# A change to a kernel

A Trainium2 kernel in raw Bass. Each change is traced through the code before it is run; then its result is given, and at the end why.

## The inputs

From the reference program:

~~~python
D_MODEL = 1024
BATCH = 1
SEQ = 512
DEPTH = 2
HEAD_DIM = 64
GROUP_HEADS = 4
GROUP_WIDTH = GROUP_HEADS * HEAD_DIM
N_GROUPS = 4
D_MIX = N_GROUPS * GROUP_WIDTH
NSA_HEADS = GROUP_HEADS
GDN_HEADS = GROUP_HEADS
MLSTM_HEADS = GROUP_HEADS
CMP_STRIDE = 16
CMP_BLOCK = 2 * CMP_STRIDE
CMP_HIDDEN = 256
SLC_BLOCK = 64
N_SLC = 16
N_LOCAL_SLC = 2
WINDOW = 512
Q_BLOCK = 128
FORCE = 1e6
N_BUCKETS = 32
MAX_DISTANCE = 128
SC_WIDTH = 3
GDN_CONV = 4
GDN_CHUNK = 64
MLSTM_CHUNK = 64
D_FF = 2816
N_SUBLAYERS = 3
EPS = 1e-6
D_IN = sum(s for _, s in IN_LAYOUT)
D_MIX_2 = D_MODEL
D_SGU = D_MIX_2 // 2
SGU_GROUPS = 4
SGU_GROUP_DIM = D_SGU // SGU_GROUPS
CHUNK = 128
D_ATTN = D_MIX_2 - D_SGU
N_HEADS = 4
HEAD_DIM_2 = D_ATTN // N_HEADS // 2
V_HEAD_DIM = 2 * HEAD_DIM_2
ROT_DIM = HEAD_DIM_2 // 4
ROPE_THETA = 500000.0
CONV_WIDTH = 3
D_IN_2 = 2 * D_SGU + 3 * D_ATTN
_first_inputs = second_inputs
_narrow_inputs = second_inputs
_drawn_inputs = setup_inputs
def setup_inputs(seed=0):
    out = dict(first_inputs(seed))
    for name, value in second_inputs(seed + 1).items():
        if name != "x":
            out[name + "_2"] = value
    return out
def setup_inputs(seed=0):
    import zlib
    import numpy as np
    out = dict(_drawn_inputs(seed))
    spreads = {}
    factors = {'q_norm_g': 8.0,
     'k_norm_g': 8.0,
     'gdn_norm_g': 8.0,
     'mlstm_norm_g': 8.0,
     'mix_norm_g': 2.828,
     'lambda_q1_2': 4.917,
     'lambda_k1_2': 3.483}
    for name, (base, spread) in spreads.items():
        noise = np.random.default_rng([zlib.crc32(name.encode()), seed]).standard_normal(out[name].shape)
        drawn = base * np.exp(spread * noise) if base else spread * noise
        out[name] = jnp.asarray(drawn.astype(out[name].dtype))
    for name, factor in factors.items():
        out[name] = (out[name] * factor).astype(out[name].dtype)
    return out
~~~

## The kernel

This version passes the check below. Parts that the changes do not touch are left out, as marked.

~~~python
from contextlib import ExitStack
import numpy as np
import concourse.bass as bass
from concourse import mybir
F32 = mybir.dt.float32
F32R = mybir.dt.float32r
I32 = mybir.dt.int32
ALU = mybir.AluOpType
ACT = mybir.ActivationFunctionType
AX = mybir.AxisListType
P = 128
T = 512
# ... lines 13 to 15 left out
L = 2
# ... lines 17 to 32 left out
ADA_DN2 = 28
ADA_END = 36
# ... lines 35 to 41 stand in the diff
U_OUTC = U_OUT + KT
U_UP2 = U_OUTC + 2
U_DN2 = U_UP2 + 4
# ... lines 45 to 51 stand in the diff
C_MIXB = C_GDW + 24
C_MIXA = C_MIXB + 2
# ... lines 54 to 84 left out
PA_Q, PA_KS, PA_KW, PA_KC, PA_VC, PA_VSW, PS, PB_B, PB_C, PB_X = 0, 2, 3, 4, 5, 6, 7, 8, 10, 12
PC_Q, PC_K, PC_V, PC_Z, PD_Q, PD_K, PD_V, PD_O = 14, 16, 18, 20, 22, 24, 26, 28
# ... lines 87 to 89 left out
HD = 64
NB = 32
NCB = 31
MASKED = -1e30
Y_EARLY = (PA_Q, PA_Q + 1, PB_B, PB_B + 1, PD_O, PD_O + 1)
Y_HIGH = (PA_VSW, PB_C, PB_X, PB_X + 1, PC_V, PC_V + 1)
# ... lines 96 to 98 left out
A_BANK = (4, 6)
TURN_BANK = (0, 1, 4, 5)
# ... lines 101 to 112 stand in the diff
SPLIT_K = 6
def position(d):
    return d if d < 12 else 2 * d - 11 if d < 20 else d + C_UNITS
UNIT = {position(d): d for d in range(N_IN)}
# ... lines 117 to 126 left out
def landed(tile):
    return ORDER.index(tile) + 1
def places():
    at = {}
    def put(p, q, *step):
        at.setdefault((p, q), []).append(step)
# ... lines 133 to 144 left out
        p, q = (6, 7, 8, 9, 10, 11, 13, 15)[u // 2], 1 + 2 * (u % 2)
        put(p, q, "d", u)
# ... lines 147 to 175 stand in the diff
    put(28, 0, "hid_exp")
    put(28, 2, "hid_gate")
# ... lines 178 to 187 left out
    put(33, 3, "c_add", 0)
# ... lines 189 to 195 stand in the diff
          QQ + 3, QK_ + 3, QA + 3, QU, QU + 1, QU + 2, QU + 3)
def landed2(tile):
    return ORDER2.index(tile) + 1
def places2():
    at = {}
    def put(p, q, *step):
        at.setdefault((p, q), []).append(step)
# ... lines 203 to 212 left out
    for c, (p, q) in enumerate(((5, 1), (6, 1), (8, 0), (9, 1), (11, 1), (12, 1), (14, 3), (15, 1))):
# ... lines 214 to 241 left out
HALVES = (slice(0, W2), slice(W2, T))
MS_BANK = (6, 5)
# ... lines 244 to 255 stand in the diff
    "c_xu": 20, "c_zp": 24, "c_pu": 24, "c_u": 2, "c_uc": 2, "c_w": 2, "c_wc": 2, "c_wp": 3, "c_vn": 8,
    "c_o": 4, "c_od": 4, "c_sp": 3, "c_st": 12, "a_x2": 10, "a_x2h": 2, "a_x2l": 2, "a_v": 15,
    "a_v6": 1, "a_yc": 4, "a_exp": 4, "a_cmp": 9, "a_cv": 8,
    "a_s": 32, "a_l": 32, "a_nm": 8, "a_e": 32, "a_t": 32,
# ... lines 260 to 262 left out
SECOND_COUNTS = {"w_in0": 704, "w_in1": 704, "w_hi": 88, "w_lo": 88, "w_used": 88, "sil": 22, "g_mul": 22, "g_hi": 22,
    "g_lo": 22, "x_new": 16, "ada_in0": 16, "ada_in1": 16, "mod_set": 1, "pool": 26, "sumsq": 2, "ms": 4,
    "ln": 12, "rstd": 4, "last_sq": 4, "hf": 32, "h_hi": 32, "h_lo": 32, "pm": 20, "conv_silu": 8, "b_pool": 1,
    "b_cv": 3, "b_ss": 1, "b_rs": 1, "n_sq": 4, "n_ss": 4, "n_rs": 4, "n_out": 4, "d_vt": 4, "d_vd": 4,
    "o_sq": 4, "o_v": 12, "o_rs": 4, "o_t": 4, "c_kt": 8, "c_v1": 8, "c_vt": 4, "c_a": 4, "c_v2": 8, "c_qd": 8,
    "c_z": 44, "c_xu": 88, "c_u": 4, "c_uc": 4, "c_w": 4, "a_v": 32, "a_cv": 16, "a_s": 32, "a_l": 32,
# ... lines 269 to 396 left out
def build(nc, a, out):
    ctx = ExitStack()
    with ctx:
# ... lines 400 to 434 left out
        sumsq = place("sumsq", [P, T])
        sqt = place("sqt", [P, T])
        rstd = place("rstd", [P, T])
        xn = place("xn", [P, 2, T])
        hf = place("hf", [P, 2, T])
        o_misc = top[0]
        sil = place("sil", [P, T])
        gf = place("gf", [P, T])
        cst = place("cst", [P, X_END])
        pars = [place(f"par{i}", [P, max(C_END1, E_END)]) for i in range(2)]
        par = pars[0]
# ... lines 446 to 457 left out
        pm = place("pm", [P, 2 * FT, T], at=o_g)
# ... lines 459 to 504 left out
        cv = xn
        smt = rstd
        AR = sil
        MR = gf
        NM = [pm[:, PB_B + h, :] for h in range(H)]
        VD = pmv("VD", 34, [P, TT, H, HD + 1])
        WD = pmv("WD", 36.25, [P, 2, P])
        WT_ = pmv("WTm", 36.75, [P, 2, T])
# ... lines 513 to 519 stand in the diff
        OQ = htv("OQ", 10, [P, TT, H * HD])
        def st(h, j, i0, i1):
# ... lines 522 to 526 left out
        XX = [pmv(f"XX{h}", PD_Q + h, [P, TT, P]) for h in range(H)]
# ... lines 528 to 535 left out
        VTM = [pmv(f"VTM{i}", PA_KS + i, [P, TT, P]) for i in range(2)]
        EGP = [pmv(f"EGP{i}", PA_KC + i, [P, T]) for i in range(2)]
# ... lines 538 to 572 left out
        ANG = hf[:, 0, :]
# ... lines 574 to 612 left out
        S = Names()
        layer_sems = []
        names = {}
        def sem(name, layered=True):
            s = ctx.enter_context(nc.semaphore(name))
            if layered:
                layer_sems.append(s)
                names[s.num] = name
            return s
        S.const_in = sem("const_in", False)
        S.x_in = sem("x_in", False)
        S.x_turned = sem("x_turned", False)
        S.x_copied = sem("x_copied", False)
        S.tab_in = sem("tab_in", False)
        S.tab_set = sem("tab_set", False)
        S.bias_ps = sem("bias_ps", False)
        S.bias_sb = sem("bias_sb", False)
        S.bias_out = sem("bias_out", False)
        S.skew_in = sem("skew_in", False)
        S.bm_ps = sem("bm_ps", False)
        S.bm_set = sem("bm_set", False)
        S.cb_set = sem("cb_set", False)
        S.fin = sem("fin", False)
        S.stored = sem("stored", False)
        S.pos_in = sem("pos_in", False)
        S.trig_v = sem("trig_v", False)
        S.trig_a = sem("trig_a", False)
        S.flat = sem("flat", False)
        S.cond = sem("cond", False)
        S.sq0 = sem("sq0")
        S.sq0_used = sem("sq0_used", False)
        S.ada0_done = sem("ada0_done", False)
        S.w_in0 = sem("w_in0")
        S.w_in1 = sem("w_in1")
        S.w_hi = sem("w_hi")
        S.w_lo = sem("w_lo")
        S.w_used = sem("w_used")
        S.sil = sem("sil")
        S.g_mul = sem("g_mul")
        S.g_hi = sem("g_hi")
        S.g_lo = sem("g_lo")
        S.x_new = sem("x_new")
        S.x_mid = sem("x_mid")
        S.x_part = sem("x_part")
        S.r_in0 = sem("r_in0")
        S.r_in1 = sem("r_in1")
        S.r_in = [S.r_in0, S.r_in1]
        S.q_sum = sem("q_sum")
        S.q_hi = sem("q_hi")
        S.q_lo = sem("q_lo")
        S.q_p = sem("q_p")
        S.q_c = sem("q_c")
        S.q_v = sem("q_v")
        S.q_s = sem("q_s")
        S.t_s = sem("t_s")
        S.t_hi = sem("t_hi")
        S.t_lo = sem("t_lo")
        S.t_d = sem("t_d")
        S.c_zero = sem("c_zero")
        S.o_used = sem("o_used")
        S.x_half = sem("x_half")
        S.par_in = sem("par_in", False)
        S.ada_in0 = sem("ada_in0")
        S.ada_in1 = sem("ada_in1")
        S.ada_in2 = sem("ada_in2")
        S.ada_in3 = sem("ada_in3")
        S.ada_sum = sem("ada_sum")
        S.ada_done = sem("ada_done")
        S.mod_set = sem("mod_set")
        S.pool = sem("pool")
        S.sumsq = sem("sumsq")
        S.ms = sem("ms")
        S.ln = sem("ln")
        S.rstd = sem("rstd")
        S.last_sq = sem("last_sq")
        S.half_ps = sem("half_ps")
        S.hf = sem("hf")
        S.h_hi = sem("h_hi")
        S.h_lo = sem("h_lo")
        S.mixc_in0 = sem("mixc_in0")
        S.mixc_in1 = sem("mixc_in1")
        S.mixc_in2 = sem("mixc_in2")
        S.mixc_in3 = sem("mixc_in3")
        S.pm = sem("pm")
        S.cv = sem("cv")
        S.conv_silu = sem("conv_silu")
        S.g_sig = sem("g_sig")
        S.sm_v = sem("sm_v")
        S.sm_a = sem("sm_a")
        S.ar_ps = sem("ar_ps")
        S.colp = sem("colp")
        S.b_pool = sem("b_pool")
        S.b_cv = sem("b_cv")
        S.b_ss = sem("b_ss")
        S.b_rs = sem("b_rs")
        S.n_sq = sem("n_sq")
        S.n_ss = sem("n_ss")
        S.n_rs = sem("n_rs")
        S.n_out = sem("n_out")
        S.d_nmp = sem("d_nmp")
        S.d_nm = sem("d_nm")
        S.d_vt = sem("d_vt")
        S.d_vd = sem("d_vd")
        S.d_one = sem("d_one")
        S.d_s = sem("d_s")
        S.d_wd = sem("d_wd")
        S.d_wt = sem("d_wt")
        S.d_nd = sem("d_nd")
        S.d_post = sem("d_post")
        S.d_sv = sem("d_sv")
        S.o_sq = sem("o_sq")
        S.o_v = sem("o_v")
        S.o_rs = sem("o_rs")
        S.o_t = sem("o_t")
        S.c_kt = sem("c_kt")
        S.c_v1 = sem("c_v1")
        S.c_vt = sem("c_vt")
        S.c_a = sem("c_a")
        S.c_bp = sem("c_bp")
        S.c_gp = sem("c_gp")
        S.c_grp = sem("c_grp")
        S.c_v2 = sem("c_v2")
        S.c_kk = sem("c_kk")
        S.c_kq = sem("c_kq")
        S.c_qd = sem("c_qd")
        S.c_xt = sem("c_xt")
        S.c_nk = sem("c_nk")
        S.c_z = sem("c_z")
        S.c_zc = sem("c_zc")
        S.c_xz = sem("c_xz")
        S.c_xu = sem("c_xu")
        S.c_zp = sem("c_zp")
        S.c_pu = sem("c_pu")
        S.c_u = sem("c_u")
        S.c_uc = sem("c_uc")
        S.c_w = sem("c_w")
        S.c_wc = sem("c_wc")
        S.c_wp = sem("c_wp")
        S.c_vn = sem("c_vn")
        S.c_o = sem("c_o")
        S.c_od = sem("c_od")
        S.c_sp = sem("c_sp")
        S.c_st = sem("c_st")
        S.a_x2 = sem("a_x2")
        S.a_x2h = sem("a_x2h")
        S.a_x2l = sem("a_x2l")
        S.a_v = sem("a_v")
        S.a_v6 = sem("a_v6")
        S.a_yc = sem("a_yc")
        S.a_exp = sem("a_exp")
        S.a_cmp = sem("a_cmp")
        S.a_cv = sem("a_cv")
        S.a_s = sem("a_s")
        S.a_l = sem("a_l")
        S.a_nm = sem("a_nm")
        S.a_e = sem("a_e")
        S.a_t = sem("a_t")
        S.a_tc = sem("a_tc")
        S.a_pv = sem("a_pv")
        S.a_yv = sem("a_yv")
        S.y_hi = sem("y_hi")
        S.y_lo = sem("y_lo")
        S.w_in = [S.w_in0, S.w_in1]
        S.ws_in = S.ada_in0
        S.bs_in = S.ada_in1
        S.ws_set = S.b_pool
        S.lam_v = S.b_cv
        S.lam_ps = S.b_ss
        S.lam_e = S.b_rs
        S.gelu = S.conv_silu
        S.rot_ps = S.c_kt
        S.rot_cos = S.c_qd
        S.rot_sin = S.c_v1
        S.rot_x = S.c_v2
        S.va_t = S.d_vt
        S.va_sb = S.d_vd
        S.vg_t = S.c_vt
        S.vg_sb = S.c_a
        S.mixed = S.c_u
        S.mix_b = S.c_uc
        S.mix_y = S.c_w
        S.s_ps = S.a_s
        S.s_max = S.a_l
        S.s_neg = S.a_nm
        S.s_exp = S.a_e
        S.s_small = S.a_v
        S.s_diff = S.a_cv
        S.s_t = S.a_t
        S.s_tsb = S.a_tc
        S.s_val = S.a_pv
        S.s_y = S.a_yv
        S.f_tap = S.c_z
        S.f_conv = S.c_xu
        S.ada_in = [S.ada_in0, S.ada_in1, S.ada_in2, S.ada_in3]
        S.ada0_in = S.ada_in
# ... lines 808 to 810 left out
        def begin(l):
            nonlocal par
            par = pars[l % 2]
            for s in layer_sems:
                base[s.num] = ADA_START.get(names[s.num], 0) + min(l, L) * FIRST_COUNTS.get(names[s.num], 0) + max(l - L, 0) * SECOND_COUNTS.get(names[s.num], 0)
        def at(s, n):
            return base[s.num] + n
# ... lines 818 to 970 left out
        def _(act):
# ... lines 972 to 1171 left out
            def inverse_roots(ns):
                for n in ns:
                    act.wait_ge(S.n_ss, at(S.n_ss, n + 1))
                    o = bank[NORM_BANK[n]]
                    act.activation(o[:, :], o[:, :], ACT.Ln, bias=eps64 if HEAD_NORMS[n][2] else eps,
                                   scale=HEAD_NORMS[n][1]).then_inc(S.ln, 1)
                    logs[0] += 1
                act.wait_ge(S.ln, at(S.ln, logs[0]))
                for n in ns:
                    o = bank[NORM_BANK[n]]
                    act.activation(o[:, :], o[:, :], ACT.Exp, scale=-0.5).then_inc(S.n_rs, 1)
# ... lines 1183 to 1211 left out
            def step(name, *k):
                r = slice(R_F, R_F + 8)
                if name == "gates":
                    act.activation(sma[r, :], par[r, C_SMA:C_SMA + 1], ACT.Exp).then_inc(S.sm_a, 1)
# ... lines 1216 to 1219 left out
                elif name == "decay":
                    for p in (slice(0, 12), slice(R_BE, R_BE + 4)):
                        act.activation(pm[p, PS, :], pm[p, PS, :], ACT.Sigmoid).then_inc(S.g_sig, 1)
                    log_exp()
                elif name == "d_scales":
                    for h in range(H):
                        act.wait_ge(S.d_nmp, at(S.d_nmp, h + 1))
                        act.activation(NM[h], bank[SCALE_BANK[h]][:, :], ACT.Copy, scale=-1.0).then_inc(S.d_nm, 1)
# ... lines 1228 to 1231 left out
                elif name == "blocks":
                    act.wait_ge(S.a_x2, at(S.a_x2, 5 * k[0] + 5))
# ... lines 1234 to 1236 left out
                elif name == "d_gate":
                    act.wait_ge(S.pm, at(S.pm, landed(PD_O + 1)))
# ... lines 1239 to 1247 left out
                elif name == "silu":
                    for i in range(k[0], k[0] + 2):
                        act.wait_ge(S.cv, at(S.cv, 4 * (i + 1)))
                        act.activation(pm[:, PC_Q + CONVS[i], :], cv[:, i % 2, :], ACT.Silu).then_inc(S.conv_silu, 1)
# ... lines 1252 to 1267 left out
            def mixers_in():
                hi_in(3, KT)
                steps(1, 3)
                for p in range(2, N_MIX):
                    for q in range(4):
# ... lines 1273 to 1279 stand in the diff
                    act.activation(VTM[p][:, :, :], bank[2 + p][:, :].rearrange("p (t c) -> p t c", t=TT),
# ... lines 1281 to 1292 left out
                act.wait_ge(S.pm, at(S.pm, N_IN))
# ... lines 1294 to 1299 left out
                for k in range(1, 7):
# ... lines 1301 to 1317 left out
                    elif k == 4:
                        act.wait_ge(S.n_out, at(S.n_out, len(HEAD_NORMS) + 2))
# ... lines 1320 to 1357 left out
            for k in range(KT):
# ... lines 1359 to 1364 left out
                else:
                    mm.then_inc(S.last_sq, 2)
# ... lines 1367 to 1547 left out
        def _(dve):
# ... lines 1549 to 1752 left out
            def lo_seam(u, i):
                dve.wait_ge(S.w_hi, at(S.w_hi, u + i + 1))
                high, low = W3[SEAM_W[i]]
                dve.tensor_tensor(low[:, 0:KT, :], wR[i % 2][:, 0:KT, :], high[:, 0:KT, :].bitcast(F32),
                                  ALU.subtract).then_inc(S.w_lo, 1)
# ... lines 1758 to 1797 left out
            def norm(n, sub, u, last=None, wide=None):
                def full(e, k):
                    return hf[:, k % 2, HALVES[e]] if wide is None else HB[e][k // TT][:, k % TT, :]
                def high(e, k):
                    c = HALVES[e]
                    dve.scalar_tensor_tensor(full(e, k), xT[:, k, c], modA[:, sub * KT + k:sub * KT + k + 1], rstd[:, c],
                                             ALU.mult, ALU.mult).then_inc(S.hf, 1)
                def low(e, k):
                    c = HALVES[e]
                    dve.wait_ge(S.h_hi, at(S.h_hi, 2 * KT * n + KT * e + k + 1))
                    dve.scalar_tensor_tensor(hL[:, k, c], full(e, k), mod[:, 3 * sub * KT + k:3 * sub * KT + k + 1],
                                             hH[:, k, c].bitcast(F32), ALU.add, ALU.subtract).then_inc(S.h_lo, 1)
# ... lines 1810 to 1812 left out
                for e in range(2):
                    dve.wait_ge(S.rstd, at(S.rstd, 2 * n + e + 1))
                    high(e, 0)
                    high(e, 1)
                    for k in range(KT):
# ... lines 1818 to 1820 left out
                        if k + 2 < KT:
                            if wide is None:
                                dve.wait_ge(S.h_lo, at(S.h_lo, 2 * KT * n + KT * e + k + 1))
# ... lines 1824 to 1826 left out
            def conv(dst, src, wcol, taps, sem, n, d):
                if d == 0:
                    dve.tensor_scalar(dst, src, col(wcol + taps - 1), None, ALU.mult).then_inc(sem, 1)
                else:
                    dve.wait_ge(sem, at(sem, n + d))
                    dve.scalar_tensor_tensor(dst[:, d:], src[:, 0:T - d], col(wcol + taps - 1 - d), dst[:, d:],
                                             ALU.mult, ALU.add).then_inc(sem, 1)
            def blocks(j):
# ... lines 1835 to 1847 stand in the diff
                dve.tensor_tensor(X2HL[j][:, :, 32:64], X2[:, :, :], X2HL[j][:, :, 0:32].bitcast(F32),
                                  ALU.subtract).then_inc(S.a_x2l, 1)
            def norm_out(n):
                tile = HEAD_NORMS[n][0]
                dve.wait_ge(S.n_rs, at(S.n_rs, n + 1))
                y = pm[:, tile, :]
# ... lines 1854 to 1859 stand in the diff
            def hid():
# ... lines 1861 to 1863 left out
                dve.tensor_copy(HIC[:, :], HID[:, :, NCB]).then_inc(S.a_v, 1)
# ... lines 1865 to 2007 left out
            def step(name, *k):
# ... lines 2009 to 2023 left out
                elif name == "d_values":
                    for p in range(2):
                        dve.wait_ge(S.d_vt, at(S.d_vt, p + 1))
                        dve.tensor_copy(VD[:, :, 2 * p:2 * p + 2, 0:HD],
                                        bank[2 + p][:, :].rearrange("p (t h d) -> p t h d", t=TT, h=2)).then_inc(S.d_vd, 1)
# ... lines 2029 to 2062 left out
                elif name == "conv":
                    i, d = k
                    j = CONVS[i]
                    if d == 0:
                        dve.wait_ge(S.pm, at(S.pm, landed(PC_Q + j)))
                        if i >= 2:
                            dve.wait_ge(S.conv_silu, at(S.conv_silu, i - 1))
# ... lines 2070 to 2095 left out
            def mixers_in():
                def keep(d):
                    dve.wait_ge(S.w_used, at(S.w_used, U_IN + position(d) + 1))
                    t = ORDER[d]
                    dve.tensor_scalar(pm[:, t, :], bank[2 if d == 2 else d % 2][:, :], par[:, C_BIN + t:C_BIN + t + 1], None,
# ... lines 2101 to 2105 left out
                for p in range(2, N_MIX):
                    for q in range(4):
                        if q == 3 and p in UNIT:
                            keep(UNIT[p])
                        if q == split_at(p):
                            lo_in(p + 2, KT if p + 2 < N_MIX else NE)
# ... lines 2112 to 2118 stand in the diff
                for p in range(2):
                    dve.wait_ge(S.c_kt, at(S.c_kt, p + 1))
                    dve.tensor_copy(KTM[p][:, :, :], v4(p)).then_inc(S.c_v1, 1)
                for p in range(2):
                    dve.wait_ge(S.c_bp, at(S.c_bp, p + 1))
                    dve.wait_ge(S.c_vt, at(S.c_vt, 2))
                    dve.tensor_tensor(KBT[p][:, :], pm[:, PC_K + p, :], bank[4 + p][:, :], ALU.mult).then_inc(S.c_v1, 1)
# ... lines 2126 to 2130 left out
                def cols(h):
                    return slice(h % 2 * HD, (h % 2 + 1) * HD)
# ... lines 2133 to 2169 left out
                for p in range(2):
                    for h in (2 * p, 2 * p + 1):
                        keys(h)
                    if p == 0:
                        dve.wait_ge(S.mixc_in0, at(S.mixc_in0, 16))
# ... lines 2175 to 2356 left out
            def rotations(part):
# ... lines 2358 to 2369 left out
                elif part == 1:
# ... lines 2371 to 2373 left out
                    for turn in range(3):
                        src = r if turn else ANG
# ... lines 2376 to 2539 left out
            def up2(ubase, next_tiles):
                def taps(i, half, b):
# ... lines 2542 to 2547 left out
                def turn(i, tiles, b=0):
# ... lines 2549 to 2559 left out
                    dve.wait_ge(S.sil, at(S.sil, i + 1))
                    dve.tensor_tensor(gf[:, :], xn[:, 1, :], sil[:, :], ALU.mult).then_inc(S.g_mul, 1)
                    if later(i) and not first:
                        lo(ubase + 2 * i + 3, tiles, 1)
                    dve.wait_ge(S.g_mul, at(S.g_mul, i + 1))
                    dve.tensor_copy(gH[:, i, :], gf[:, :]).then_inc(S.g_hi, 1)
                    dve.wait_ge(S.g_hi, at(S.g_hi, i + 1))
                    dve.tensor_tensor(gL[:, i, :], gf[:, :], gH[:, i, :].bitcast(F32), ALU.subtract).then_inc(S.g_lo, 1)
# ... lines 2568 to 2588 left out
            dve.tensor_scalar(XG[KT - 1][:, :], xT[:, KT - 1, :], e_fin[:, KT - 1:KT], None, ALU.mult).then_inc(S.h_hi, 1)
            dve.wait_ge(S.rstd, at(S.rstd, 1))
# ... lines 2591 to 2595 left out
        def _(pool):
            def square_sum(xbase, n, gain=None):
                c = (2 * KT - 3) * n
                for m in range(KT - 1):
# ... lines 2600 to 2602 left out
                    if m:
                        pool.wait_ge(S.pool, at(S.pool, c + 2 * m))
                        pool.tensor_tensor(sumsq[:, :], sumsq[:, :], rstd[:, :], ALU.add).then_inc(S.pool, 1)
                        pool.wait_ge(S.pool, at(S.pool, c + 2 * m + 1))
                    if gain is not None:
                        pool.tensor_scalar(XG[m][:, :], xT[:, m, :], gain[:, m:m + 1], None, ALU.mult).then_inc(S.hf, 1)
                pool.sem_inc(S.sumsq, 1)
            def late_square_sum():
                for m in range(1, KT - 2):
# ... lines 2612 to 2614 left out
                    sq = rstd[:, :] if m % 2 else hf[:, 0, :]
                    pool.tensor_tensor(sumsq[:, :], sumsq[:, :], sq, ALU.add).then_inc(S.pool, 1)
                pool.wait_ge(S.pool, at(S.pool, 2 * (2 * KT - 3) + KT - 3))
                pool.sem_inc(S.sumsq, 1)
# ... lines 2619 to 2625 stand in the diff
                        pool.wait_ge(S.n_ss, at(S.n_ss, n - 1))
# ... lines 2627 to 2635 stand in the diff
                for j in range(2):
                    y = pm[:, PB_C + j, :]
                    pool.tensor_tensor(y, y, pm[:, PB_X + j, :], ALU.mult).then_inc(S.b_pool, 1)
                pool.wait_ge(S.pm, at(S.pm, landed(PB_B + 1)))
# ... lines 2640 to 2683 left out
            def ffn(f, n, ubase, udn, between=None):
# ... lines 2685 to 2698 left out
                pool.wait_ge(S.h_lo, at(S.h_lo, h0 + KT))
# ... lines 2700 to 2709 left out
                pool.wait_ge(S.w_lo, at(S.w_lo, ubase + 4))
                for i in range(4):
                    sums(2, i)
                for q0, q1 in ((2, Q_A - 1), (Q_A, NQ - 1)):
                    if q0 > 2:
                        pool.wait_ge(S.w_lo, at(S.w_lo, udn + KT - 1))
                        for i in range(2):
                            sums(q0, i)
                        pool.wait_ge(S.w_lo, at(S.w_lo, udn + KT))
# ... lines 2719 to 2769 left out
        def _(pe):
# ... lines 2771 to 2869 left out
                def half(o, w, k0, start):
                    wh, wl = w
                    for k in range(TT):
                        r = k0 + k
                        pe.matmul(o, wh[:, k, :], hH[:, r, :], start=start and k == 0, stop=False)
                        pe.matmul(o, wl[:, k, :], hH[:, r, :], start=False, stop=False)
                        mm = pe.matmul(o, wh[:, k, :], hL[:, r, :], start=False, stop=not start and k == TT - 1)
                    return mm
# ... lines 2878 to 2996 left out
            def mean_square(n, e, late=False):
# ... lines 2998 to 3008 left out
                if e == 0:
                    pe.wait_ge(S.last_sq, at(S.last_sq, 2 * n + 1))
                pe.matmul(o, ones, sqt[:, c], start=False, stop=True).then_inc(S.ms, 1)
# ... lines 3012 to 3034 left out
            def head_sum(n):
                pe.wait_ge(S.n_sq, at(S.n_sq, n + 1))
                for e in range(2):
                    mm = pe.matmul(bank[NORM_BANK[n]][half(e), :], heads[half(e), half(e)], NSQ[n][half(e), :], start=True, stop=True)
                mm.then_inc(S.n_ss, 1)
            def turn_tiles(b, src, sem):
# ... lines 3041 to 3047 left out
            def half(h):
                return slice(h % 2 * HD, (h % 2 + 1) * HD)
            def numden(h):
                pe.wait_ge(S.d_sv, at(S.d_sv, 2 * TT * (h // 2 + 1) - 1 + h % 2))
                if h == 0:
                    pe.wait_ge(S.d_nm, at(S.d_nm, 2))
                    pe.wait_ge(S.d_vd, at(S.d_vd, 2))
# ... lines 3055 to 3062 left out
            def scores_d(u):
# ... lines 3064 to 3066 left out
                if u == 0:
                    pe.wait_ge(S.sm_v, at(S.sm_v, n_cols(1)))
                    pe.wait_ge(S.d_nm, at(S.d_nm, H))
                if j == 0:
                    pe.wait_ge(S.pm, at(S.pm, landed(PD_Q + h // 2)))
                if u:
                    pe.wait_ge(S.d_sv, at(S.d_sv, u))
                for e in range(2):
                    pe.matmul(bank[6 + e][:, j * P:], pm[half(e), PD_K + h // 2, j * P:(j + 1) * P],
                              pm[half(e), PD_Q + h // 2, j * P:], start=True, stop=True).then_inc(S.d_s, 1)
# ... lines 3077 to 3089 left out
            def attention_a(n, h):
                i, b = n // 2, n % 2
                u = 4 * n + h
                if h == 0 and n >= 2:
# ... lines 3094 to 3106 stand in the diff
                    if u >= 2:
                        pe.wait_ge(S.a_tc, at(S.a_tc, u - 1))
# ... lines 3109 to 3113 left out
            def step(name, *k):
                if name == "d_values":
                    pe.wait_ge(S.pm, at(S.pm, landed(PD_V + 1)))
                    for p in range(2):
                        turn_tiles(2 + p, lambda t: pm[:, PD_V + p, t * P:(t + 1) * P], S.d_vt)
                elif name == "d_running":
                    pe.wait_ge(S.g_sig, at(S.g_sig, 2))
                    pe.wait_ge(S.sm_v, at(S.sm_v, 5))
                    pe.matmul(bank[7][0:4, :], cst[:, X_SA:X_SA + 4], pm[:, PS, :], start=True, stop=True).then_inc(S.ar_ps, 1)
# ... lines 3123 to 3129 left out
                elif name == "d_scales":
                    pe.wait_ge(S.d_vd, at(S.d_vd, 2))
                    for h in range(H):
                        pe.matmul(bank[SCALE_BANK[h]][:, :], bc(ident[0:4, h:h + 1], [4, P]), MR[0:4, :], start=True,
                                  stop=True).then_inc(S.d_nmp, 1)
# ... lines 3135 to 3138 left out
                elif name == "norm":
                    n, = k
                    if n == 0:
                        pe.wait_ge(S.d_nm, at(S.d_nm, H))
                    else:
                        pe.wait_ge(S.n_out, at(S.n_out, n))
                    head_sum(n)
# ... lines 3146 to 3152 stand in the diff
                    attention_a(*k)
                elif name == "hid_turn":
# ... lines 3155 to 3159 left out
                elif name == "keys":
                    pe.wait_ge(S.a_v, at(S.a_v, n_a_hid(1)))
                    pe.wait_ge(S.mixc_in2, at(S.mixc_in2, 16))
                    pe.wait_ge(S.mixc_in3, at(S.mixc_in3, 16))
# ... lines 3164 to 3196 left out
            def mixers_in():
# ... lines 3198 to 3201 left out
                for p in range(3, N_MIX):
                    pe.wait_ge(S.w_lo, at(S.w_lo, U_IN + p + 1))
# ... lines 3204 to 3213 left out
                        compress((p - 12) // 2)
                        steps(p, 3)
# ... lines 3216 to 3222 stand in the diff
                pe.wait_ge(S.a_l, at(S.a_l, 8 * H))
                for p in range(2):
                    turn_tiles(2 + p, lambda t: pm[:, PC_V + p, t * P:(t + 1) * P], S.c_vt)
                pe.wait_ge(S.a_yv, at(S.a_yv, n_a_y(TT - 1)))
                pe.wait_ge(S.a_yc, at(S.a_yc, 3))
                for p in range(2):
                    r = R_BE + 2 * p
                    for e in range(2):
# ... lines 3231 to 3237 stand in the diff
                pe.wait_ge(S.c_a, at(S.c_a, n_c_vtc(2)))
                for h in range(H):
# ... lines 3240 to 3246 stand in the diff
                            mm = pe.matmul(bank[b0 + e][:, t * P:(t + 1) * P],
                                           pm[half(e), PC_K + p, t * P:(t + 1) * P], r[half(e), t * P:(t + 1) * P],
# ... lines 3249 to 3255 left out
                by_key(0, KQ_BANK[0], pm[:, PC_Q, :], S.c_kq)
# ... lines 3257 to 3271 left out
                def square(k, h, last):
# ... lines 3273 to 3281 left out
                    if k == 2 and h == 1:
                        pe.wait_ge(S.n_out, at(S.n_out, len(HEAD_NORMS) + 2))
# ... lines 3284 to 3637 left out
            pe.wait_ge(S.hf, at(S.hf, KT - 1))
# ... lines 3639 to 3642 left out
            pe.wait_ge(S.sumsq, at(S.sumsq, 1))
            pe.wait_ge(S.last_sq, at(S.last_sq, 2))
# ... lines 3645 to 3648 left out
            mm.then_inc(S.ms, 1)
            for t in (0, 1, 3):
                turn_x(t, 1, TT, KT - 1, False)
            pe.wait_ge(S.h_hi, at(S.h_hi, 1))
            for t in (0, 1):
                turn_x(t, 1, KT - 1, KT, True)
            pe.wait_ge(S.ln, at(S.ln, 1))
# ... lines 3656 to 3686 left out
    for src in np.flatnonzero(d < ROT):
# ... lines 3688 to 3706 left out
SPLIT = (("a_q", 256), ("a_k_cmp", 64), ("a_v_cmp", 64), ("a_k_slc", 64), ("a_v_slc", 64), ("a_k_win", 64), ("a_v_win", 64),
         ("a_gate", 12), ("b_b", 256), ("b_c", 256), ("b_x", 256), ("c_q", 256), ("c_k", 256), ("c_v", 256), ("c_beta", 4),
         ("c_alpha", 4), ("c_z", 256), ("d_q", 256), ("d_k", 256), ("d_v", 256), ("d_i", 4), ("d_f", 4), ("d_o", 256))
def project_columns():
    at, o = {}, 0
    for n, w in SPLIT:
        at[n] = np.arange(o, o + w)
        o += w
    pad = o
    s = np.full(P, pad)
# ... lines 3717 to 3724 stand in the diff
    f = lambda n: np.asarray(inputs[n])
    r = constants()
# ... lines 3727 to 3731 left out
    order = project_columns()
    w_in = np.concatenate([f("w_in"), z(L, D, 1)], axis=2)[:, :, order]
    b_in = np.concatenate([f("b_in"), z(L, 1)], axis=1)[:, order]
# ... lines 3735 to 3750 left out
    half = lambda w: w.reshape(L, 2, P, HD).transpose(0, 2, 1, 3)
# ... lines 3752 to 3758 left out
    taps = lambda v: v.reshape(L, v.shape[1], -1, P).transpose(0, 3, 2, 1).reshape(L, P, -1)
# ... lines 3760 to 3794 left out
~~~

## The check

Each version is built for the chip and then run in the instruction-level simulator with its race detector on. The run must end, and the outputs must be finite and agree with the reference within bounds. A version can fail by a data race, a semaphore race, a deadlock, NaN or inf, wrong values, a read of memory that it has not written, or a refusal by the build. The simulator fills memory that was never written with NaN and refuses most reads of bytes that still belong to an earlier tile.

## Change 1, to the kernel above

~~~diff
--- before.py
+++ after.py
@@ -35,7 +35,7 @@
 U_UP1 = 0
 U_DN1 = U_UP1 + 4
 U_IN = U_DN1 + 2 * KT
-N_IN = 30
+N_IN = 28
 C_UNITS = 8
 N_MIX = N_IN + C_UNITS
 U_OUT = U_IN + N_MIX
@@ -45,7 +45,8 @@
 C_NORM = 0
 C_ADAB = C_NORM + 3 * KT
 C_BIN = C_ADAB + NMOD
-C_QG = C_BIN + N_IN
+N_COL = 30
+C_QG = C_BIN + N_COL
 C_KG = C_QG + 1
 C_SCW = C_KG + 1
 C_GDW = C_SCW + 6
@@ -101,12 +102,13 @@
 KQ_BANK = (6, 7, 2, 3)
 PARTS = {"turned": (0, 6), "first_state": (6, 12), "u1": (12, 15), "s1": (15, 18), "u2": (18, 21), "s2": (21, 24),
          "u3": (24, 30), "last": (30, 42), "normed": (42, 48)}
-HEAD_NORMS = ((PA_Q, 1.0, 1), (PA_Q + 1, 1.0, 1), (PA_KS, 1.0 / HD, 0), (PA_KW, 1.0 / HD, 0),
+HEAD_NORMS = ((PA_Q, 1.0, 1), (PA_Q + 1, 1.0, 1), (PA_KS, 1.0 / HD, 0),
               (PC_K, 1.0, 0), (PC_K + 1, 1.0, 0), (PC_Q, 64.0, 1), (PC_Q + 1, 64.0, 1))
-NORM_BANK = (4, 4, 4, 4, 0, 1, 6, 7)
+NORM_BANK = (4, 4, 4, 0, 1, 6, 7)
+N_A = 3
 SCALE_BANK = (2, 3, 4, 7)
-ORDER = (PS, PD_V, PD_V + 1, PD_K, PD_Q, PD_K + 1, PD_Q + 1, PA_KC, PA_VC, PD_O, PD_O + 1,
-         PA_Q, PA_Q + 1, PA_KS, PA_KW, PA_VSW, PC_K, PC_K + 1, PC_V, PC_V + 1, PC_Q, PC_Q + 1,
+ORDER = (PS, PD_V, PD_V + 1, PD_K, PD_Q, PD_K + 1, PD_Q + 1, PA_KC, PD_O, PD_O + 1,
+         PA_Q, PA_Q + 1, PA_KS, PA_VSW, PC_K, PC_K + 1, PC_V, PC_V + 1, PC_Q, PC_Q + 1,
          PB_X, PB_X + 1, PB_C, PB_C + 1, PB_B, PB_B + 1, PC_Z, PC_Z + 1)
 CONVS = (2, 3, 4, 5, 0, 1)
 SEAM_W = (2, 0, 1, 2)
@@ -147,29 +149,29 @@
     for h, a, b in ((0, (9, 3), (10, 0)), (1, (10, 2), (11, 0)), (2, (15, 3), (16, 3)), (3, (17, 1), (17, 3))):
         put(*a, "d_sum", h)
         put(*b, "d_div", h)
-    for n, a, b in ((0, (13, 0), (13, 2)), (1, (15, 0), (15, 2)), (2, (17, 0), (17, 2)), (3, (19, 0), (19, 2))):
+    for n, a, b in ((0, (13, 0), (13, 2)), (1, (15, 0), (15, 2)), (2, (17, 0), (17, 2))):
         put(*a, "norm", n)
         put(*b, "norm_out", n)
     put(18, 3, "d_reduce")
     put(19, 0, "d_scale")
     put(19, 3, "d_turn")
     put(20, 0, "d_out")
-    put(20, 3, "a_values")
-    put(21, 0, "a_values_copy")
+    put(19, 1, "a_values")
+    put(19, 2, "a_values_copy")
     for a in range(4 * 9):
-        if a < 16:
-            p, q = (21, 23, 25, 27)[a // 4], a % 4
+        if a < 20:
+            p, q = (20 + 2 * (a // 5), 3) if a % 5 == 0 else (21 + 2 * (a // 5), a % 5 - 1)
         else:
-            p, q = 28 + (a - 16) // 2, 1 + 2 * (a % 2)
+            p, q = 28 + (a - 20) // 2, 1 + 2 * (a % 2)
         put(p, q, "a", a // 4, a % 4)
-    for i, taps in enumerate((((23, 0), (23, 1), (23, 2), (23, 3)), ((25, 0), (25, 1), (25, 2), (25, 3)),
-                              ((27, 0), (27, 1), (27, 2), (27, 3)), ((28, 0), (28, 1), (28, 2), (28, 3)),
-                              ((29, 1), (29, 2), (29, 3), (30, 0)), ((30, 1), (30, 2), (30, 3), (31, 0)))):
+    for i, taps in enumerate((((18, 1), (18, 2), (19, 1), (19, 3)), ((20, 1), (20, 2), (21, 1), (21, 3)),
+                              ((22, 1), (22, 2), (23, 1), (23, 3)), ((24, 1), (24, 2), (25, 1), (25, 3)),
+                              ((26, 1), (26, 2), (27, 1), (27, 3)), ((28, 0), (28, 2), (29, 0), (29, 2)))):
         for d, (p, q) in enumerate(taps):
             put(p, q, "conv", i, d)
-    put(26, 3, "silu", 0)
-    put(29, 0, "silu", 2)
-    put(31, 1, "silu", 4)
+    put(22, 1, "silu", 0)
+    put(26, 1, "silu", 2)
+    put(30, 0, "silu", 4)
     put(27, 0, "hid_copy")
     put(27, 2, "hid_turn")
     put(27, 3, "hid")
@@ -189,7 +191,7 @@
     put(34, 1, "c_out", 1)
     for j in range(2):
         for d in range(3):
-            put(35 + j, d, "b_conv", j, d)
+            put(33 + j, d, "b_conv", j, d)
     return at
 PLACE = places()
 ORDER2 = (QV, QV + 1, QV + 2, QV + 3, QQ, QK_, QA, QQ + 1, QK_ + 1, QA + 1, QQ + 2, QK_ + 2, QA + 2,
@@ -244,12 +246,12 @@
 LAST_BANK = ((0, 1), (4, 5), (6, 7), (2, 3))
 SUMS = slice(3 * P, 3 * P + TT)
 ADA_PARTS = ((0, 4), (4, 8), (8, 14), (14, 16))
-FIRST_COUNTS = {"w_in0": 704, "w_in1": 704, "w_hi": 88, "w_lo": 88, "w_used": 88, "sil": 4, "g_mul": 4, "g_hi": 44,
+FIRST_COUNTS = {"w_in0": 688, "w_in1": 688, "w_hi": 86, "w_lo": 86, "w_used": 86, "sil": 4, "g_mul": 4, "g_hi": 44,
     "g_lo": 44, "x_new": 24, "x_mid": 16, "ada_in0": 480, "ada_in1": 480, "ada_in2": 96, "ada_in3": 96, "ada_sum": 72,
-    "ada_done": 36, "mod_set": 10, "pool": 31, "sumsq": 3, "ms": 6, "ln": 19, "rstd": 6, "last_sq": 6, "hf": 48,
-    "h_hi": 48, "h_lo": 48, "mixc_in0": 16, "mixc_in1": 16, "mixc_in2": 16, "mixc_in3": 16, "pm": 30, "cv": 24,
+    "ada_done": 36, "mod_set": 10, "pool": 31, "sumsq": 3, "ms": 6, "ln": 18, "rstd": 6, "last_sq": 6, "hf": 48,
+    "h_hi": 48, "h_lo": 48, "mixc_in0": 16, "mixc_in1": 16, "mixc_in2": 16, "mixc_in3": 16, "pm": 28, "cv": 24,
     "conv_silu": 6, "g_sig": 2, "sm_v": 9, "sm_a": 5, "ar_ps": 1, "colp": 1, "b_pool": 6, "b_cv": 6, "b_ss": 1,
-    "b_rs": 1, "n_sq": 8, "n_ss": 8, "n_rs": 8, "n_out": 10, "d_nmp": 4, "d_nm": 4, "d_vt": 2, "d_vd": 2,
+    "b_rs": 1, "n_sq": 7, "n_ss": 7, "n_rs": 7, "n_out": 9, "d_nmp": 4, "d_nm": 4, "d_vt": 2, "d_vd": 2,
     "d_one": 1, "d_s": 16, "d_wd": 16, "d_wt": 28, "d_nd": 4, "d_post": 16, "d_sv": 16, "o_sq": 3, "o_v": 12,
     "o_rs": 3, "o_t": 6, "c_kt": 2, "c_v1": 16, "c_vt": 2, "c_a": 24, "c_bp": 2, "c_gp": 2, "c_grp": 4,
     "c_v2": 20, "c_kk": 4, "c_kq": 4, "c_qd": 3, "c_xt": 4, "c_nk": 20, "c_z": 24, "c_zc": 24, "c_xz": 20,
@@ -513,7 +515,7 @@
         ST_ = [pmv(f"STm{i}", 38.75 + 2.5 * i, [P, TT * (TT + 1) // 2 * P]) for i in range(2)]
         ODD = pmv("ODD", PB_X, [P, TT, H * HD])
         OQD = pmv("OQD", 38.75, [P, TT, H * HD])
-        NSQ = [hf[:, 0, :], hf[:, 1, :], hf[:, 0, :], hf[:, 1, :], hf[:, 0, :], hf[:, 1, :], sil[:, :], gf[:, :]]
+        NSQ = [hf[:, 0, :], hf[:, 1, :], hf[:, 0, :], hf[:, 0, :], hf[:, 1, :], sil[:, :], gf[:, :]]
         YH = [pmv(f"YH{i}", t, [P, T], F32R) for i, t in enumerate(Y_HIGH)]
         YL = [pmv(f"YL{i}", t, [P, T], F32R) for i, t in enumerate(Y_EARLY)]
         OD = htv("OD", 8, [P, TT, H * HD])
@@ -1273,7 +1275,7 @@
                         if q == split_at(p):
                             hi_in(p + 2, KT if p + 2 < N_MIX else NE)
                         steps(p, q)
-                inverse_roots(range(4, 8))
+                inverse_roots(range(N_A, len(HEAD_NORMS)))
             def mix_c():
                 for p in range(2):
                     act.wait_ge(S.c_vt, at(S.c_vt, p + 1))
@@ -1835,13 +1837,13 @@
                 if j:
                     dve.wait_ge(S.a_x2h, at(S.a_x2h, j))
                     dve.wait_ge(S.a_x2l, at(S.a_x2l, j))
-                dve.wait_ge(S.pm, at(S.pm, landed(PA_KC + j)))
-                src = pm[:, PA_KC + j, :].rearrange("p (n s e) -> p n s e", s=8, e=2)
+                dve.wait_ge(S.pm, at(S.pm, landed(PA_KC)))
+                src = pm[j * HD:(j + 1) * HD, PA_KC, :].rearrange("p (n s e) -> p n s e", s=8, e=2)
                 for e in range(2):
                     r = slice(e * HD, (e + 1) * HD)
                     for g in range(2):
                         dve.tensor_copy(X2[r, 8 * g:8 * g + 8, 0:NCB],
-                                        src[r, g:g + NCB, :, e].rearrange("p n s -> p s n")).then_inc(S.a_x2, 1)
+                                        src[:, g:g + NCB, :, e].rearrange("p n s -> p s n")).then_inc(S.a_x2, 1)
                 dve.tensor_copy(X2[:, :, NCB], col(C_POS, 16)).then_inc(S.a_x2, 1)
             def blocks_lo(j):
                 dve.wait_ge(S.a_x2h, at(S.a_x2h, j + 1))
@@ -1854,6 +1856,10 @@
                 o = bank[NORM_BANK[n]]
                 if tile < PS:
                     g = C_QG if tile < PA_KS else C_KG
+                    if tile == PA_KS:
+                        for to, src in ((slice(HD, P), slice(0, HD)), (slice(0, HD), slice(HD, P))):
+                            dve.scalar_tensor_tensor(pm[to, PA_KW, :], y[src, :], par[src, g:g + 1], o[src, :],
+                                                     ALU.mult, ALU.mult)
                     dve.scalar_tensor_tensor(y, y, col(g), o[:, :], ALU.mult, ALU.mult).then_inc(S.n_out, 1)
                 else:
                     dve.tensor_tensor(y, y, o[:, :], ALU.mult).then_inc(S.n_out, 1)
@@ -2112,7 +2118,7 @@
                         steps(p, q)
                 combine(TT - 1)
                 compressed_add(1)
-                for n in range(4, 8):
+                for n in range(N_A, len(HEAD_NORMS)):
                     norm_out(n)
             def mix_c():
                 v4 = lambda b: bank[b][:, :].rearrange("p (t c) -> p t c", t=TT)
@@ -2619,7 +2625,7 @@
             def mixers_in():
                 pool.wait_ge(S.pm, at(S.pm, 1))
                 pool.memset(VD[:, :, :, HD:HD + 1], 1.0).then_inc(S.d_one, 1)
-                for n in range(4):
+                for n in range(N_A):
                     tile = HEAD_NORMS[n][0]
                     pool.wait_ge(S.pm, at(S.pm, landed(tile)))
                     if n >= 2:
@@ -2627,9 +2633,9 @@
                     pool.tensor_tensor(NSQ[n], pm[:, tile, :], pm[:, tile, :], ALU.mult).then_inc(S.n_sq, 1)
                 pool.wait_ge(S.d_post, at(S.d_post, n_d_od(H)))
                 pool.tensor_tensor(OQD[:, :, :], ODD[:, :, :], ODD[:, :, :], ALU.mult).then_inc(S.o_sq, 1)
-                pool.wait_ge(S.n_ss, at(S.n_ss, 4))
-                for n in range(4, 8):
-                    pool.wait_ge(S.conv_silu, at(S.conv_silu, 2 if n < 6 else 6))
+                pool.wait_ge(S.n_ss, at(S.n_ss, N_A))
+                for n in range(N_A, len(HEAD_NORMS)):
+                    pool.wait_ge(S.conv_silu, at(S.conv_silu, 2 if n < N_A + 2 else 6))
                     tile = HEAD_NORMS[n][0]
                     pool.tensor_tensor(NSQ[n], pm[:, tile, :], pm[:, tile, :], ALU.mult).then_inc(S.n_sq, 1)
                 pool.wait_ge(S.pm, at(S.pm, landed(PB_C + 1)))
@@ -3094,13 +3100,13 @@
                     values_a(n - 2, H - 1)
                 if n < 2 * TT and h % 2 == 0:
                     if u == 0:
-                        pe.wait_ge(S.n_out, at(S.n_out, 4))
+                        pe.wait_ge(S.n_out, at(S.n_out, N_A))
                         pe.wait_ge(S.o_v, at(S.o_v, n_o_y(2)))
                     else:
                         pe.wait_ge(S.a_l, at(S.a_l, u))
                     for e in range(2):
                         pe.matmul(bank[2 + e][:, 0:(i + 1) * P], pm[half(e), PA_Q + h // 2, i * P:(i + 1) * P],
-                                  pm[half(e), PA_KS + b, 0:(i + 1) * P], start=True, stop=True).then_inc(S.a_s, 1)
+                                  pm[half(e), PA_KS + (b ^ e), 0:(i + 1) * P], start=True, stop=True).then_inc(S.a_s, 1)
                 if n:
                     i, b, u = (n - 1) // 2, (n - 1) % 2, u - 4
                     pe.wait_ge(S.a_e, at(S.a_e, u + 1))
@@ -3146,7 +3152,7 @@
                 elif name == "d_turn":
                     head_out(0, ODD)
                 elif name == "a_values":
-                    pe.wait_ge(S.n_out, at(S.n_out, 4))
+                    pe.wait_ge(S.n_out, at(S.n_out, N_A))
                     pe.wait_ge(S.pm, at(S.pm, landed(PA_VSW)))
                     turn_tiles(4, lambda t: pm[:, PA_VSW, t * P:(t + 1) * P], S.a_cmp)
                 elif name == "a":
@@ -3216,7 +3222,7 @@
                 values_a(2 * TT - 1, H - 1)
                 pe.wait_ge(S.pm, at(S.pm, N_IN))
                 pe.wait_ge(S.a_tc, at(S.a_tc, 8 * H))
-                for n in range(4, 8):
+                for n in range(N_A, len(HEAD_NORMS)):
                     head_sum(n)
             def mix_c():
                 pe.wait_ge(S.conv_silu, at(S.conv_silu, 4))
@@ -3231,7 +3237,7 @@
                         mm = pe.matmul(bank[4 + p][half(e), :], bc(ident[:, r + e:r + e + 1], [P, HD]), pm[:, PS, :],
                                        start=True, stop=True)
                     mm.then_inc(S.c_bp, 1)
-                pe.wait_ge(S.n_out, at(S.n_out, 6))
+                pe.wait_ge(S.n_out, at(S.n_out, N_A + 2))
                 for p in range(2):
                     turn_tiles(p, lambda t: pm[:, PC_K + p, t * P:(t + 1) * P], S.c_kt)
                 pe.wait_ge(S.c_v1, at(S.c_v1, n_c_ktc(2)))
@@ -3240,7 +3246,7 @@
                     pe.matmul(bank[h][:, :], bc(ident[:, R_AL + h:R_AL + h + 1], [P, P]), pm[:, PS, :], start=True,
                               stop=True).then_inc(S.c_grp, 1)
                 pe.wait_ge(S.c_v1, at(S.c_v1, n_c_kbt(2)))
-                pe.wait_ge(S.n_out, at(S.n_out, 8))
+                pe.wait_ge(S.n_out, at(S.n_out, N_A + 4))
                 def by_key(p, b0, r, sem):
                     for t in range(TT):
                         for e in range(2):
@@ -3717,8 +3723,8 @@
     s[0:12] = at["a_gate"]
     for r, n in ((R_I, "d_i"), (R_F, "d_f"), (R_AL, "c_alpha"), (R_BE, "c_beta")):
         s[r:r + 4] = at[n]
-    order = [at["a_q"], at["a_k_slc"], at["a_k_slc"], at["a_k_win"], at["a_k_win"], at["a_k_cmp"], at["a_k_cmp"],
-             at["a_v_cmp"], at["a_v_cmp"], at["a_v_slc"], at["a_v_win"], s, at["b_b"], at["b_c"], at["b_x"],
+    none = np.full(P, pad)
+    order = [at["a_q"], at["a_k_slc"], at["a_k_win"], none, at["a_k_cmp"], at["a_v_cmp"], none, at["a_v_slc"], at["a_v_win"], s, at["b_b"], at["b_c"], at["b_x"],
              at["c_q"], at["c_k"], at["c_v"], at["c_z"], at["d_q"], at["d_k"], at["d_v"], at["d_o"]]
     return np.concatenate(order)
 def layout(inputs):
~~~

### Trace

1. Hunks, in order.
 - N_IN 30→28, so N_MIX 36. N_COL=30 keeps C_QG in place.
 - HEAD_NORMS loses PA_KW (8→7), NORM_BANK is (4,4,4,0,1,6,7), N_A=3. ORDER loses PA_VC and PA_KW.
 - `places`: norm 3 goes; a_values, attention, conv, silu and b_conv move.
 - FIRST_COUNTS: w_*, ln, pm, n_*. NSQ has seven entries.
 - ACT, DVE, Pool and PE loops and waits use N_A.
 - `blocks` reads halves of PA_KC. `norm_out` writes PA_KW from PA_KS. Scores read `PA_KS + (b ^ e)`.
 - The host column order uses `none` tiles.

2. Tile numbers. PA_KS, PA_KW, PA_KC, PA_VC, PA_VSW, PS are 2, 3, 4, 5, 6, 7. The host list gives a_q in tiles 0-1, k_slc|k_win in 2, none in 3, k_cmp|v_cmp in 4, none in 5, v_slc|v_win in 6, s in 7. There are still 30 tiles, so bias column `C_BIN + t` agrees with N_COL. `pad` names the appended zero column.

3. ORDER length: 10+10+8 = 28. Positions: d<12 stays d; d=12..19 gives 13,15,...,27; d=20..27 gives 28..35. That makes PA_KS 13, VSW 15, PC_K 17 and 19, PC_V 21 and 23, PC_Q 25 and 27, PB_X 28-29, PB_C 30-31, PB_B 32-33, PC_Z 34-35. The gaps 12,14,...,26 are the eight C_UNITS that `compress((p - 12) // 2)` uses. No position exceeds 35.

4. Counts. Units per layer go 88→86. w_in0 at 16 per second unit is 43*16 = 688. pm 28; n_sq, n_ss and n_rs 7; n_out 7+2 = 9; ln 19-1 = 18. Conv still gives cv 24 and conv_silu 6; Pool's b_pool is unchanged. N_MIX stays even, so the two-way alternation keeps its parity.

5. Does the compressed input stay right? j=0 reads rows 0-63 (k_cmp), j=1 rows 64-127 (v_cmp). Each e writes `X2[r, ...]` from the same 64 source rows, taking offset e. Previously row half r held a duplicate of those values. There are four copies plus one, and ACT waits `5 * k[0] + 5`. Starts 0 and 64 with 64 rows each are whole-quadrant shifts with one tensor input. `landed(PA_KC)` covers both j.

6. Key scores. For n=2, y rows 0-63 are slc and 64-127 win. The first added write puts slc in PA_KW rows 64-127, the second puts win in rows 0-63. Scores: b=0,e=0 takes tile 2 rows 0-63 (slc); b=0,e=1 takes tile 3 rows 64-127 (slc); b=1,e=0 takes tile 3 rows 0-63 (win); b=1,e=1 takes tile 2 rows 64-127 (win). All four are right. The head sum works per half (`heads[half(e), half(e)]`), so each half has its own norm. Gain and PSUM operands use `src`, the same rows as y. The gain column formerly served both halves and both key kinds.

7. Are the added writes ordered? Neither carries an increment. The third instruction, in place on y, increments n_out. The Trainium skill's tensor engine page gives VectorE a strict FIFO queue of depth 8, and PE waits n_out ≥ 3 both in a_values and at u=0. The in-place write follows reads of raw y on the same engine. The `gf` chain looks to have the same form as far as it is printed: in the printed lines `gf` is rewritten with a wait on sil only, after VectorE has read it for gL. No input of an added instruction is an output of its neighbour. Each has one SBUF tensor, one PSUM tensor and a pointer scalar on the same start partition, so the cross-quadrant hang condition is absent. Tile 3's later owner, VTM[1], is filled in mix_c, after attention.

8. Norm schedule. PA_KS is kept at (13,3), norm 2 is at (17,0), norm_out at (17,2). PE waits n_out ≥ 2, given at (15,2). Pool's NSQ[2] reuses hf[0] after n_ss ≥ 1. NSQ[3] and NSQ[4] reuse hf[0] and hf[1] after n_ss ≥ 3. NSQ[5] and NSQ[6] are sil and gf after conv_silu 6, as before. `n < N_A + 2` keeps keys on conv_silu 2.

9. a_values moves to (19,1). It needs n_out 3 from (17,2) and VSW from (15,3). Could bank 4 collide with d_turn at (19,3)? Formerly a_values followed d_turn with only n_out and pm waits, while scores into banks 2 and 3 wait `o_v` for the D output; this points to d_turn using 2 and 3. head_out's bank lines are left out. The a_cmp consumers are left out too.

10. Attention. a=0 at (20,3), 1..4 at (21,0..3), 5 at (22,3), 19 at (27,3), 20 at (28,1), 35 at (35,3). The order is monotone and all 36 fit in p ≤ 35. At u=0 PE waits o_v from DVE's d_out at (20,0), which is earlier, so no cycle arises.

11. Conv. i=0 starts (18,1) after keep (17,3); i=1 (20,1) after (19,3); i=2 (22,1) after (21,3); i=3 (24,1) after (23,3); i=4 (26,1) after (25,3); i=5 (28,0) after (27,3). conv 2 waits conv_silu 1: ACT's silu 0 at (22,1) needs cv 8, complete by (21,3). conv 3 needs conv_silu 2. silu 2 at (26,1) needs cv 16, complete at (25,3). conv 4 needs conv_silu 3, the first of that pair. silu 4 at (30,0) needs cv 24, complete at (29,2). No wait loops back. cv is xn, now used from p=18; the printed mixer lines show no other user, though some alias lines are left out.

12. b_conv at (33+j, d): Pool's product needs PB_C+1, kept at (31,3), and conv_silu 6 from (30,0). Both precede (33,0), and Pool needs nothing later from DVE before making it.

13. Final phase. ACT, DVE, PE and Pool all loop n=3..6, the first three of them on banks 0,1,6,7. mix_c waits 5 for PC_K and 7 for all, matching the old 6 and 8. The later `len(HEAD_NORMS) + 2` waits become 9, the total.

14. One remaining question: `SEAM_W = (2, 0, 1, 2)` is unchanged, and 38 and 36 differ modulo 3. The choice of W3 buffer at the two ends of the mixer loop is in left-out lines, so nothing printed shows a mismatch.

15. Weighing: the printed counts, layouts and orders close. The riskiest new access is PE's read of PA_KW written without its own increment; `pe.wait_ge(S.n_out, at(S.n_out, N_A))` closes it together with VectorE's in-order queue. Residual risk lies in the hidden weight rotation, and in hidden aliases of xn and bank 4. The forecast is a pass.

Verdict before the run: it passes the check (chance of passing: 73 in 100).

### Result

The version failed with a data race.

~~~text
RaceCondition: Single-core race (core 0)
WRITE(pm_80) without proper synchronization with prior op READ(pm_80) which is DVE instruction #583, but this WRITE is only synchronized with DVE instructions through #580.
Prior Instruction I-6267 : DVE TensorScalarPtr wait:S[n_rs]>=3 out=[dt.float32@pm_80_set+1443328:[[22528, 64], [1, 512]]] in=[dt.float32@pm_80_set+1024:[[22528, 64], [1, 512]], dt.float32@par0_69_set+127:[[211, 64], [1, 1]], dt.float32@bank4_set:[[512, 64], [1, 512]]] op0=AluOpType.mult reverse0=False op1=AluOpType.mult reverse1=False apply_transpose=False is_tensor_scalar_addr=False is_scalar_tensor_tensor=True is_tensor_tensor_scan=False negate_second_output=False 
Current Instruction I-6269 : DVE TensorScalarPtr out=[dt.float32@pm_80_set+1024:[[22528, 128], [1, 512]]] in=[dt.float32@pm_80_set+1024:[[22528, 128], [1, 512]], dt.float32@par0_69_set+127:[[211, 128], [1, 1]], dt.float32@bank4_set:[[512, 128], [1, 512]]] op0=AluOpType.mult reverse0=False op1=AluOpType.mult reverse1=False apply_transpose=False is_tensor_scalar_addr=False is_scalar_tensor_tensor=True is_tensor_tensor_scan=False negate_second_output=False  update:S[n_out]++1
~~~

## Trying a fix

The prior read, I-6267 (DVE #583), is the first copy added to `norm_out`: its input offset 1024 is tile 2, PA_KS, from partition 0, and its output 1443328 = 64*22528 + 3*512 is PA_KW from partition 64. The current write, I-6269, is the in-place product over all 128 partitions of tile 2. No semaphore separates them: the added calls carry no increment, so I-6269 is known to follow DVE only through #580. Step 7's strict FIFO is issue order, not completion. The second copy has the same slip. Both copies get increments, and the in-place product waits for them. A separate semaphore leaves every `n_out` count alone, and PE's existing wait for N_A then covers everything transitively.

~~~diff
--- before.py
+++ after.py
@@ -252,5 +252,5 @@
     "h_hi": 48, "h_lo": 48, "mixc_in0": 16, "mixc_in1": 16, "mixc_in2": 16, "mixc_in3": 16, "pm": 28, "cv": 24,
     "conv_silu": 6, "g_sig": 2, "sm_v": 9, "sm_a": 5, "ar_ps": 1, "colp": 1, "b_pool": 6, "b_cv": 6, "b_ss": 1,
-    "b_rs": 1, "n_sq": 7, "n_ss": 7, "n_rs": 7, "n_out": 9, "d_nmp": 4, "d_nm": 4, "d_vt": 2, "d_vd": 2,
+    "b_rs": 1, "n_sq": 7, "n_ss": 7, "n_rs": 7, "n_out": 9, "n_kw": 2, "d_nmp": 4, "d_nm": 4, "d_vt": 2, "d_vd": 2,
     "d_one": 1, "d_s": 16, "d_wd": 16, "d_wt": 28, "d_nd": 4, "d_post": 16, "d_sv": 16, "o_sq": 3, "o_v": 12,
     "o_rs": 3, "o_t": 6, "c_kt": 2, "c_v1": 16, "c_vt": 2, "c_a": 24, "c_bp": 2, "c_gp": 2, "c_grp": 4,
@@ -712,4 +712,5 @@
         S.n_rs = sem("n_rs")
         S.n_out = sem("n_out")
+        S.n_kw = sem("n_kw")
         S.d_nmp = sem("d_nmp")
         S.d_nm = sem("d_nm")
@@ -1860,5 +1861,6 @@
                         for to, src in ((slice(HD, P), slice(0, HD)), (slice(0, HD), slice(HD, P))):
                             dve.scalar_tensor_tensor(pm[to, PA_KW, :], y[src, :], par[src, g:g + 1], o[src, :],
-                                                     ALU.mult, ALU.mult)
+                                                     ALU.mult, ALU.mult).then_inc(S.n_kw, 1)
+                        dve.wait_ge(S.n_kw, at(S.n_kw, 2))
                     dve.scalar_tensor_tensor(y, y, col(g), o[:, :], ALU.mult, ALU.mult).then_inc(S.n_out, 1)
                 else:
~~~

Both copies finish before the in-place product starts, so PE's wait on `n_out` implies both PA_KW halves and the reads of bank 4. The new semaphore rises by two in each first layer, matching its FIRST_COUNTS entry, and the wait depends only on earlier DVE work. Left-out weight rotation for 36 units, earlier use of xn and the moved bank-4 transpose may still hide a second fault. Chance of passing: 77 in 100.

The patched version passed the check.

The run confirms that two increments and one wait satisfy the check, and that the guessed second fault in left-out lines did not show; it was not run on a chip. The wait cures the fault for the check and gives up no part of the change. No run tested the second copy alone, nor whether an increment on that copy alone would do.

## Why change 1 failed

The rule comes from the message: the check does not take VectorE's queue order for a write after a read on that engine. Before the change, one in-place product per tile, with its own increment, was all that `norm_out` issued.

On the chip the failing order would likely hold. Under the Trainium skill's VectorE hold model, the second copy reads SBUF and PSUM from partition 64 and the in-place product reads both from 0, so the product is held until all earlier Vector instructions finish. The page calls this a model, and no chip run shows it (not run).

On a chip. Only the checker objects to this; by the code and the pages no harm to the result on a chip follows (not run).

The trace in hindsight. Step 7 went wrong. It saw that "Neither carries an increment" and then closed on "a strict FIFO queue of depth 8". It even named the write after a read, "The in-place write follows reads of raw y on the same engine", and took the shared engine for enough. The sentence "No input of an added instruction is an output of its neighbour" is true of a read after a write and does not touch this case, where the third call's output `y` is the input of both added calls.

Its precedent, the `gf` chain, was said to have "a wait on sil only", although part of that loop is not printed. Printed code points the other way. In `norm`, `low` reads `full(e, k)`, and after it stands `dve.wait_ge(S.h_lo, at(S.h_lo, 2 * KT * n + KT * e + k + 1))`, likely ahead of a left-out `high` that rewrites the buffer. In `blocks`, the rewrite of `X2` waits `S.a_x2l`, an increment of VectorE itself. Those two places suggested the rule before the run.

Step 15 took PE's read of `PA_KW` for the riskiest new access and forecast a pass, while the message names the in-place write of `PA_KS`; whether `n_out` alone covers that read for the check was not tested. Steps 3, 4 and 6 hold; the patched version adds one count to those of step 4.

To carry over. When a raw Bass change puts a VectorE write after a VectorE read of the same bytes, look for a wait before the write that covers the completion of that read, since the checker does not take queue order for a write after a read.
